# A change to a kernel

A Trainium2 kernel in raw Bass for eight cores. Each change is traced through the code before it is run; then its result is given, and at the end why.

## The inputs

From the reference program:

~~~python
D_MODEL = 1024
BATCH = 8
SEQ = 4096
DEPTH = 1
MEM_LEN = 256
HG_HEADS = 4
HG_KEY_DIM = 128
HG_VAL_DIM = 128
HG_KW = HG_HEADS * HG_KEY_DIM
HG_VW = HG_HEADS * HG_VAL_DIM
HG_CHUNK = 64
ATT_Q_HEADS = 8
ATT_KV_HEADS = 2
ATT_GROUP = ATT_Q_HEADS // ATT_KV_HEADS
ATT_HEAD_DIM = 64
ATT_QW = ATT_Q_HEADS * ATT_HEAD_DIM
ATT_KVW = ATT_KV_HEADS * ATT_HEAD_DIM
WINDOW = 128
ATT_BLOCK = 128
ROPE_THETA = 500000.0
ROT_DIM = ATT_HEAD_DIM // 4
MEM_HEADS = 4
MEM_HEAD_DIM = D_MODEL // MEM_HEADS
D_FF = 2816
CONV_WIDTH = 3
NORM_EPS = 1e-6
IN_SPLITS = (HG_KW, HG_KW, HG_KW, HG_VW, HG_VW, ATT_QW, ATT_KVW, ATT_KVW, D_MODEL, D_MODEL)
IN_COLS = sum(IN_SPLITS)
SPLIT_IDX = [int(c) for c in np.cumsum(IN_SPLITS)[:-1]]
def setup_inputs(seed: int = 0) -> dict:
    key = jax.random.key(seed)
    ks = jax.random.split(key, 24)
    def nrm(k, shape, scale):
        return jax.random.normal(k, shape, jnp.float32) * scale
    def gain(k, shape):
        return 1.0 + 0.02 * jax.random.normal(k, shape, jnp.float32)
    L, D = DEPTH, D_MODEL
    return {
        'x': nrm(ks[0], (BATCH, SEQ, D), 1.0),
        'mem': nrm(ks[1], (BATCH, MEM_LEN, D), 1.0),
        'positions': jnp.broadcast_to(jnp.arange(SEQ, dtype=jnp.int32), (BATCH, SEQ)),
        'norm_mix': gain(ks[2], (L, D)),
        'w_in': nrm(ks[3], (L, D, IN_COLS), D ** -0.5),
        'lower_bounds': nrm(ks[4], (2, L + 1, HG_KW), 0.5),
        'hg_norm': gain(ks[5], (L, HG_VW)),
        'attn_sink': nrm(ks[6], (L, ATT_Q_HEADS), 0.5),
        'w_br_rec': nrm(ks[7], (L, HG_VW, D), HG_VW ** -0.5),
        'w_br_att': nrm(ks[8], (L, ATT_QW, D), ATT_QW ** -0.5),
        'w_mix_out': nrm(ks[9], (L, D, D), D ** -0.5),
        'norm_mem': gain(ks[10], (L, D)),
        'norm_mem_kv': gain(ks[11], (L, D)),
        'w_mem_q': nrm(ks[12], (L, D, D), D ** -0.5),
        'w_mem_kv': nrm(ks[13], (L, D, 2 * D), D ** -0.5),
        'w_mem_o': nrm(ks[14], (L, D, D), D ** -0.5),
        'norm_ffn': gain(ks[15], (L, D)),
        'w_up': nrm(ks[16], (L, D, 2 * D_FF), D ** -0.5),
        'conv_w': nrm(ks[17], (L, CONV_WIDTH, D_FF), CONV_WIDTH ** -0.5),
        'conv_b': nrm(ks[18], (L, D_FF), 0.01),
        'w_down': nrm(ks[19], (L, D_FF, D), D_FF ** -0.5),
        'final_norm': gain(ks[20], (D,)),
    }
~~~

## The kernel

This version passes the check below. Parts that the changes do not touch are left out, as marked.

~~~python
import numpy as np
import concourse.bass as bass
import concourse.mybir as mybir
from concourse.bass_utils import run_bass_kernel_spmd
F32 = mybir.dt.float32
BF16 = mybir.dt.bfloat16
I32 = mybir.dt.int32
AF = mybir.ActivationFunctionType
ALU = mybir.AluOpType
D = 1024
KC = 8
T = 512
# ... lines 13 to 17 left out
DFF = 2816
JF = DFF // 128
# ... lines 20 to 28 left out
RING_A = [("fzf", 2), ("q", 4), ("gr", 2), ("mg", 12), ("wo", 4), ("mq", 4), ("mo", 4)]
RING_B = [("up", 22), ("dn", 11)]
GROUPS = [("fzf", "q", "gr"), ("mg", "wo"), ("mq", "mo"), ("up",), ("dn",)]
def wall_index():
# ... lines 33 to 40 left out
    for g, names in enumerate(GROUPS):
# ... lines 42 to 46 left out
        bounds.append(off)
# ... lines 48 to 60 left out
def build_wall(inp):
    w_in = inp["w_in"][0]
    segs = []
    def add(arr):
        segs.append(arr.reshape(128, -1))
# ... lines 66 to 81 left out
    wba = inp["w_br_att"][0].reshape(2, 4, 64, D).transpose(1, 0, 2, 3).reshape(512, D)
# ... lines 83 to 109 left out
def build_consts():
# ... lines 111 to 121 left out
        if r < 16:
            invf[pp, 0] = inv_freq[r % 8]
            phase_s[pp, 0] = np.pi if r < 8 else 0.0
    key = p[:, None]
    q = np.arange(128)[None, :]
    ones = np.ones((128, 128))
    arrs = [chunk & (s <= t), chunk & (s >= t), m01, invf, phase_c, phase_s,
            np.eye(128), ones / D, ones / 128, ones, key >= q, key <= q]
    return np.ascontiguousarray(np.concatenate([np.asarray(a, np.float32) for a in arrs], axis=1))
def offsets(table):
    index = {}
    off = 0
    for name, n in table:
        index[name] = (off, n)
        off += n
    return index, off
class Lane:
    def __init__(self, eng):
        self.e = eng
        self.passed = {}
    def wait_ge(self, sem, n):
        if n > self.passed.get(sem, 0):
            self.e.wait_ge(sem, n)
            self.passed[sem] = n
def stage_order(NT):
    order = [("n1S", 0), ("n1M", 0), ("nkS", 0), ("nkM", 0), ("an", 0)]
    for i in range(NT):
        y = [("sc", i - 1, p) for p in range(5)] if i else []
        for name in ("fz", "sc", "qr", "e1", "sc", "ir", "e2", "sc", "n1S", "kv", "an", "n1M", "e3", "sc", "kT", "sc", "mk"):
            if name == "sc":
                order += [y.pop(0)] if y else []
            elif name in ("n1S", "n1M", "an"):
# ... lines 154 to 185 stand in the diff
    nc = bass.Bass("TRN2", target_bir_lowering=False)
    NT = SEQ // T
    NBLK = SEQ // 128
    widx, wgroup, wcast0, wbounds, LTOT = wall_index()
    pidx, NPAR = offsets(PARAMS)
    cidx, NCON = offsets(CONSTS)
    bidx, NCONB = offsets(CONSTB)
    x_d = nc.dram_tensor("x", [128, KC, SEQ], F32, kind="ExternalInput").ap()
    mem_d = nc.dram_tensor("mem", [128, KC, MEM], F32, kind="ExternalInput").ap()
    pos_d = nc.dram_tensor("pos", [1, SEQ], I32, kind="ExternalInput").ap()
    wall_d = nc.dram_tensor("wall", [128, LTOT], F32, kind="ExternalInput").ap()
    par_d = nc.dram_tensor("par", [128, NPAR], F32, kind="ExternalInput").ap()
    con_d = nc.dram_tensor("con", [128, NCON + NCONB], F32, kind="ExternalInput").ap()
    out_d = nc.dram_tensor("out", [128, KC, SEQ], F32, kind="ExternalOutput").ap()
    wscr_d = nc.dram_tensor("wscr", [128, LTOT], BF16).ap()
    ob_d = nc.dram_tensor("obscr", [NBLK, 128, 512], F32).ap()
    nts_d = nc.dram_tensor("ntscr", [NT, 128, KC * T], BF16).ap()
    vs_d = nc.dram_tensor("vscr", [NT, 128, 4 * 512], BF16).ap()
    sqs_d = nc.dram_tensor("sqscr", [NT, 128, 4 * T], BF16).ap()
    rot_d = nc.dram_tensor("rotscr", [NT, 128, 2 * T], F32).ap()
    k_d = nc.dram_tensor("kscr", [128, SEQ], BF16).ap()
    VW = 66
    v_d = nc.dram_tensor("vvscr", [128, NBLK * 2 * VW], BF16).ap()
    def sb(name, shape, dt):
        return nc.alloc_sbuf_tensor("sb_" + name, shape, dt)
    con = sb("con", [128, NCON], F32)
    conb = sb("conb", [128, NCONB], BF16)
    par = sb("par", [128, NPAR], F32)
    cwh = sb("cwh", [128, 88], F32)
    sm = sb("sm", [128, 56], F32)
    hT = [sb(f"hT{i}", [128, KC, HWID], F32) for i in range(2)]
    nA = sb("nA", [128, KC, T], BF16)
    nF = sb("nF", [128, KC, T], BF16)
    XA = sb("XA", [128, 20, T], BF16)
    XF = sb("XF", [128, JF, T], BF16)
    LF = sb("LF", [128, 4, T + 4], F32)
    BQ = sb("BQ", [128, 4, T], F32)
    TH = sb("TH", [128, 4, T], F32)
# ... lines 224 to 228 left out
    Vm = sb("Vm", [128, 2, D], BF16)
# ... lines 230 to 233 left out
    U = sb("U", [128, 4, 128], F32)
    S16 = sb("S16", [128, 2, 4, 128], BF16)
    KTw = sb("KTw", [128, 6 * 128], BF16)
    Vw = sb("Vw", [128, 6, 2, VW], BF16)
    PT = sb("PT", [128, 6, 512], BF16)
    oatok = sb("oatok", [128, 2, 512], BF16)
    dsm = sb("dsm", [128, 2, 8], F32)
    la = sb("la", [128, 4, NCH], F32)
    lbt = sb("lbt", [128, 4, NCH], F32)
    lg = sb("lg", [128, 4, NCH], F32)
    gam = sb("gam", [128, 2, 4, NCH], F32)
    carry = sb("carry", [128, 2, 4], F32)
    gcar = sb("gcar", [128, JF, 2], F32)
    ucar = sb("ucar", [128, 2, JF], F32)
    bnd = sb("bnd", [128, 2, JF], F32)
    bt = sb("bt", [128, 2, JF], F32)
    actl = sb("actl", [128, JF], BF16)
    PS = [nc.alloc_psum_tensor(f"ps{i}", [128, 512], F32) for i in range(8)]
    sems = {}
    def S(name):
        if name not in sems:
            sems[name] = nc.alloc_semaphore("s_" + name)
        return sems[name]
    def cs(name):
        off, n = cidx[name]
        return con[:, off:off + n]
    def cb(name):
        off, n = bidx[name]
        return conb[:, off:off + n]
    def pr(name, a, b):
        off, _ = pidx[name]
        return par[:, off + a:off + b]
    OG, OA, QR = 8, 12, 16
    hp = lambda ti: hT[(ti + 1) % 2]
    nbuf = lambda idx: nA if idx % 2 == 0 else nF
    scan_home = lambda u: XF if u < 8 and u % 2 else XA
# ... lines 270 to 276 stand in the diff
    nM = XA[:, 12:16, :].rearrange("p a (b n) -> p (a b) n", b=2)
    MK = XA[:, 16:20, :].rearrange("p a n -> p (a n)")
    VAW = XF[:, 16:18, :].rearrange("p a n -> p (a n)")
    PTi = PT[:, :, :].bitcast(I32).rearrange("p (a b) n -> p a (b n)", b=2)
    PTf = PT[:, :, :].bitcast(F32).rearrange("p (a b) n -> p a (b n)", b=2)
    posi = oatok[:, :, :].bitcast(I32).rearrange("p a n -> p (a n)")
    order = stage_order(NT)
    where = {st: i for i, st in enumerate(order)}
    assert len(where) == len(order)
    norm_no = {}
    for st in order:
# ... lines 288 to 297 stand in the diff
        return 4 * (n - 1 if n < 64 else n - 2) + hd + 1
    def chunk_of(u, ci):
        return ci if u >= 8 else NCH - 1 - ci
    def pair_of(u, p):
        return p if u >= 8 else 3 - p
    sc_no, pt_no = {}, {}
    for a in range(NBLK):
        for kv in range(2):
            for s in range(3):
                if 0 <= a - 1 + s < NBLK:
                    sc_no[a, kv, s] = len(sc_no) + 1
                    if s != 1:
                        pt_no[a, kv, s] = len(pt_no) + 1
    blocks_of = lambda a: [s for s in range(3) if 0 <= a - 1 + s < NBLK]
    sc_end = lambda ti: sc_no[4 * ti + 3, 1, 2 if 4 * ti + 4 < NBLK else 1] if ti >= 0 else 0
    bank_of = {}
    loads = {"A": [], "B": []}
    freed = {"A": [], "B": []}
    nslots = {"A": NA, "B": NB}
    def pe_program():
        pe = Lane(nc.tensor)
        PE = nc.tensor
        at = {"pos": 0, "X": 0, "Y": 0}
        bank_free = {}
        def take(ring, key, sem, n):
            b = (4 if ring == "X" else 0) + at[ring] % 4
            at[ring] += 1
            if b in bank_free:
                pe.wait_ge(*bank_free[b])
            bank_free[b] = (sem, n)
            bank_of[key] = b
            return PS[b]
        def weights(ring, name, sem, n, pos=None):
            m = len(loads[ring])
            loads[ring].append(name)
            freed[ring].append((sem, n, at["pos"] if pos is None else pos))
# ... lines 334 to 343 left out
        def norm_M(kind, t):
            q = nq(kind, t)
            N = MEM if kind == "nk" else 1 if kind == "ep" else T
            ps = take("Y" if kind in ("fin", "ep") else "X", ("ms", q), S("rs"), 2 * q + 1)
            pe.wait_ge(S("conb"), 16)
            for k in range(KC):
                pe.wait_ge(S("sq"), 8 * q + k + 1)
                PE.matmul(ps[:, 0:N], cb("onesD"), squares_home(kind, k)[:, 0:N], start=(k == 0), stop=(k == KC - 1)).then_inc(S("msk"), 1)
        def fz(u):
# ... lines 353 to 356 left out
            for hd in range(4):
                if u < 8:
                    w, o, n, q = WR[:, 0:4096], hd * 1024, nbuf(u), nq("n1", u)
                else:
                    if hd % 2 == 0:
                        w = weights("A", f"fzf{hd // 2}", S("fz"), 4 * u + hd + 2)
                    o, n, q = hd % 2 * 1024, nA, None
                ps = take("X", ("fz", u, hd), S("th"), 4 * u + hd + 1)
                project(ps, w, o, lambda k: n[:, k, :], q=q).then_inc(S("fz"), 1)
# ... lines 366 to 393 left out
        def mk(i):
            pe.wait_ge(S("mkl"), 16 * (i + 1))
            pe.wait_ge(S("nrm"), 8 * nq("nk", 0) + 8)
# ... lines 397 to 406 left out
        def kT(u):
# ... lines 408 to 410 left out
            for half in range(2):
                ps = take("X", ("kT", u, half), S("ktok"), 2 * u + half + 1)
# ... lines 413 to 417 left out
                mm.then_inc(S("kT"), 1)
        def scan_out(u, p):
            pi, qt, v = pair_of(u, p), scan_home(u), vt_home(u)
            o_done = (S("obc"), 4 * u + p + 1) if u < 8 else (S("osum"), 4 * (u - 8) + p + 1)
            pso = take("Y" if u < 8 else "X", ("o", u, p), *o_done)
# ... lines 423 to 435 left out
        def sc(u, p):
# ... lines 437 to 440 left out
            ring = "Y" if u < 8 else "X"
# ... lines 442 to 453 left out
            for ci in (2 * p, 2 * p + 1):
                n = 8 * u + ci
                p0 = 64 * (chunk_of(u, ci) % 2)
                psU = take(ring, ("Up", n), S("U"), 4 * n + 4)
# ... lines 458 to 468 left out
        def gr(ti):
            for hd in range(4):
                if hd % 2 == 0:
                    w = weights("A", f"gr{hd // 2}", S("gr"), 4 * ti + hd + 2)
                ps = take("X", ("gr", ti, hd), S("sgr"), 4 * ti + hd + 1)
                project(ps, w, hd % 2 * 1024, lambda k: nA[:, k, :]).then_inc(S("gr"), 1)
        def att(ti, k, kvh):
# ... lines 476 to 490 left out
            if k <= 3:
# ... lines 492 to 494 left out
                for s in blocks_of(a):
                    ps = take("X", ("sc", a, kvh, s), S("pexp"), sc_no[a, kvh, s])
                    PE.matmul(ps[:, :].rearrange("p (h t) -> p h t", h=4), KTw[rows, (k + s) * 128:(k + s + 1) * 128],
                              XA[rows, QR:QR + 4, k * 128:(k + 1) * 128], start=True, stop=True).then_inc(S("sc"), 1)
# ... lines 499 to 506 left out
        def og1(ti):
# ... lines 508 to 512 left out
        def m(ti, j):
# ... lines 514 to 527 left out
            pe.wait_ge(S("og"), 4 * ti + 4)
# ... lines 529 to 532 left out
        def wo(ti, half):
            pe.wait_ge(S("mg"), 24 * ti + 24)
            for j in range(4 * half, 4 * half + 4):
                if j % 2 == 0:
                    w = weights("A", f"wo{j // 2}", S("wo"), 8 * ti + j + 2)
                ps = take("X", ("wo", 8 * ti + j), S("h1"), 8 * ti + j + 1)
                project(ps, w, j % 2 * 1024, lambda k: XA[:, k, :]).then_inc(S("wo"), 1)
        def mq(ti, half):
            for j in range(4 * half, 4 * half + 4):
                if j % 2 == 0:
                    w = weights("A", f"mq{j // 2}", S("mq"), 8 * ti + j + 2)
                ps = take("X", ("mq", 8 * ti + j), S("qm"), 8 * ti + j + 1)
                project(ps, w, j % 2 * 1024, lambda k: nA[:, k, :], q=nq("nm", ti)).then_inc(S("mq"), 1)
        def mh(ti, h):
# ... lines 547 to 568 left out
        def mo(ti, half):
            pe.wait_ge(S("om"), 8 * ti + 8)
            for j in range(4 * half, 4 * half + 4):
                if j % 2 == 0:
                    w = weights("A", f"mo{j // 2}", S("mo"), 8 * ti + j + 2)
                ps = take("X", ("mo", 8 * ti + j), S("h2"), 8 * ti + j + 1)
                project(ps, w, j % 2 * 1024, lambda k: XA[:, OG + k, :]).then_inc(S("mo"), 1)
        def up(ti, jf):
            i = JF * ti + jf
            w = weights("B", f"up{jf}", S("pg"), i + 1)
            ps = take("Y", ("pu", i), S("fx"), i + 1)
            project(ps, w, 0, lambda k: nF[:, k, :], q=nq("nf", ti)).then_inc(S("pu"), 1)
            ps = take("Y", ("pg", i), S("si"), i + 1)
            project(ps, w, 1024, lambda k: nF[:, k, :]).then_inc(S("pg"), 1)
        dnw = {}
        def down(tj, j, rhs, N, stage):
            ps = take("Y", ("dn", 8 * tj + j), S("h3"), 8 * tj + j + 1)
            for k in range(JF):
                f = j * JF + k
                if f % 16 == 0:
                    last = (f + 15) // JF
                    dnw["w"] = weights("B", f"dn{f // 16}", S("dn"), 8 * tj + last + 1, stage(last))
                mm = PE.matmul(ps[:, 0:N], dnw["w"][:, f % 16 * 128:f % 16 * 128 + 128], rhs(k), start=(k == 0), stop=(k == JF - 1))
            return mm
        def dn(ti, j):
            pe.wait_ge(S("fx"), JF * (ti + 1))
            down(ti, j, lambda k: XF[:, k, :], T, lambda jl: where["dn", ti, jl]).then_inc(S("dn"), 1)
        def ep(_):
            pe.wait_ge(S("actl"), 4)
            for j in range(8):
                down(NT, j, lambda k: actl[:, k:k + 1], 1, lambda jl: where["ep", 0]).then_inc(S("dn"), 1)
        stage = {"n1M": lambda t: norm_M("n1", t), "nkM": lambda t: norm_M("nk", t), "nmM": lambda t: norm_M("nm", t),
                 "nfM": lambda t: norm_M("nf", t), "finM": lambda t: norm_M("fin", t), "epM": lambda t: norm_M("ep", t),
                 "fz": fz, "qr": qr, "ir": ir, "kv": kv, "mk": mk, "kT": kT, "sc": sc, "q": q, "gr": gr, "at": att, "og1": og1,
                 "m": m, "wo": wo, "mq": mq, "mh": mh, "mo": mo, "up": up, "dn": dn, "ep": ep}
        for pos, st in enumerate(order):
            at["pos"] = pos
            if st[0] in stage:
                stage[st[0]](*st[1:])
    def act_program():
        ac = Lane(nc.scalar)
        act = nc.scalar.activation
        copy = nc.scalar.copy
        eps = sm[:, 48:49]
        def norm_S(kind, t):
            q = nq(kind, t)
            N = MEM if kind == "nk" else 1 if kind == "ep" else T
            ac.wait_ge(S("msk"), 8 * q)
            if kind == "n1":
                src, c0 = hT[t % 2], H0
                ac.wait_ge(S(f"xl{t % 2}"), 16 * (t // 2 + 1))
                ac.wait_ge(S("sqd"), 4 * t)
            elif kind == "nk":
                src, c0 = BQm, 0
# ... lines 623 to 634 stand in the diff
                    ac.wait_ge(ready[kind][0], ready[kind][1] + k + 1)
                act(squares_home(kind, k)[:, 0:N], src[:, k, c0:c0 + N], AF.Square).then_inc(S("sq"), 1)
        def norm_M(kind, t):
            q = nq(kind, t)
            N = MEM if kind == "nk" else 1 if kind == "ep" else T
            rs = RS[:, q % 2, 0:N]
            ac.wait_ge(S("msk"), 8 * q + 8)
            ac.wait_ge(S("nrm"), 8 * (q - 1))
            act(rs, PS[bank_of["ms", q]][:, 0:N], AF.Ln, bias=eps).then_inc(S("rs"), 1)
            ac.wait_ge(S("rs"), 2 * q + 1)
            act(rs, rs, AF.Exp, scale=-0.5).then_inc(S("rs"), 1)
        def an(idx):
            for s in range(2):
                ac.wait_ge(S("rp"), 11 * idx + 6 + 5 * s)
                act(rot[:, s, :], rot[:, s, :], AF.Sin).then_inc(S("sin"), 1)
        def fz(u):
# ... lines 651 to 657 stand in the diff
        def qr(u):
            for hd in range(4):
                ac.wait_ge(S("qr"), 4 * u + hd + 1)
                ac.wait_ge(S("sqd"), 4 * u + hd - 1)
                act(MG[:, hd % 2, :], PS[bank_of["qr", u, hd]][:, :], AF.Tanh, scale=0.5).then_inc(S("qs"), 1)
        def e1(u):
            d = 1 if u < 8 else 0
            ac.wait_ge(S("smv"), 4)
# ... lines 666 to 673 stand in the diff
                act(LF[:, hd, 1:T + 1], TH[:, hd, :], AF.Ln, scale=sm[:, 8 + c:9 + c], bias=sm[:, 16 + c:17 + c]).then_inc(S("lf"), 1)
        def e2(u):
            sign = 1.0 if u < 8 else -1.0
            ac.wait_ge(S("hv"), hv_base(u + 1))
            act(LF[:, :, 1:T + 1], BQ[:, :, :], AF.Exp, scale=sign).then_inc(S("ex"), 1)
            ac.wait_ge(S("ex"), 2 * u + 1)
            act(BQ[:, :, :], BQ[:, :, :], AF.Exp, scale=-sign).then_inc(S("ex"), 1)
            ac.wait_ge(S("lg"), 3 * u + 2)
            ac.wait_ge(S("U"), 32 * (u - 1))
            act(gam[:, u % 2], lg[:, :, :], AF.Exp).then_inc(S("gam"), 1)
        def ir(u):
            ac.wait_ge(S(f"vst{u % 2}"), 16 * (u // 2))
            ac.wait_ge(S("hgo"), 4 * (u - 1))
            v = vt_home(u)
            for blk in range(4):
                ac.wait_ge(S("ir"), 4 * u + blk + 1)
                copy(v[:, blk, :], PS[bank_of["ir", u, blk]][:, :]).then_inc(S("vt"), 1)
        def kv(u):
            ac.wait_ge(S("init"), 1)
            ac.wait_ge(S("vwst"), 16 * u)
            ac.wait_ge(S("va"), u + 1)
            copy(Vw[:, 0:4, :, 0:64], PS[bank_of["va", u]][:, :].rearrange("p (b g c) -> p b g c", b=4, g=2)).then_inc(S("vst"), 1)
        def mk(i):
            ac.wait_ge(S("mk"), i + 1)
            psr = PS[bank_of["mk", i]][:, :].rearrange("p (a b) -> p a b", a=2)
            if i < 4:
                copy(KmT[:, 2 * i:2 * i + 2, :], psr).then_inc(S("mkc"), 1)
            else:
                copy(Vm[:, :, 256 * (i - 4):256 * (i - 3)], psr).then_inc(S("mkc"), 1)
        def kT(u):
            ac.wait_ge(S("Up"), 8 * u)
            ac.wait_ge(S("ogm"), 4 * (u - 8))
            for half in range(2):
                ac.wait_ge(S("kT"), 2 * u + half + 1)
                psb = PS[bank_of["kT", u, half]][:, :].bitcast(BF16)
                copy(ktok[:, 2 * half:2 * half + 2, :], psb.rearrange("p (b n) -> p b n", b=2)).then_inc(S("ktok"), 1)
        def sc(u, p):
            if p < 4:
                for ci in (2 * p, 2 * p + 1):
# ... lines 713 to 718 left out
                    for hd in range(4):
                        ac.wait_ge(S("U"), 4 * (n - 1) + hd + 1)
                        act(S16[:, n % 2, hd, :], U[:, hd, :], AF.Copy, scale=gam[:, u % 2, hd, c:c + 1]).then_inc(S("s16"), 1)
# ... lines 722 to 726 left out
            if p > 0 and u >= 8:
# ... lines 728 to 730 left out
                act(ktok[:, p - 1, :], TH[:, p - 1, :], AF.Square).then_inc(S("ogq"), 1)
        def gr(ti):
            ac.wait_ge(S("ro"), 8 + 4 * ti + 4)
            for hd in range(4):
                ac.wait_ge(S("gr"), 4 * ti + hd + 1)
                act(MG[:, hd, :], PS[bank_of["gr", ti, hd]][:, :], AF.Tanh, scale=0.5).then_inc(S("grt"), 1)
        def att(ti, k, kvh):
            if k <= 3:
                a = 4 * ti + k
                ac.wait_ge(S("pv"), 2 * (a - 1) + kvh + 1)
                for s in blocks_of(a):
                    i = sc_no[a, kvh, s]
                    ac.wait_ge(S("sc"), i)
                    act(PT[:, kvh * 3 + s, :], PS[bank_of["sc", a, kvh, s]][:, :], AF.Exp, scale=0.125).then_inc(S("pexp"), 1)
            if kvh == 1 and k >= 2:
                a = 4 * ti + k - 2
                ac.wait_ge(S("mo"), 8 * ti)
# ... lines 748 to 750 left out
        def og1(ti):
# ... lines 752 to 761 left out
            for i, name in ((0, "mgr"), (1, "mga")):
                ac.wait_ge(S(name), e + 1)
                act(MG[:, 2 * (j % 2) + i, :], PS[bank_of[("gr_", "ga_")[i], e]][:, :], AF.Tanh, scale=0.5).then_inc(S("sgg"), 1)
        def mq(ti, half):
            ac.wait_ge(S("wo"), 8 * ti + 8)
            for j in range(4 * half, 4 * half + 4):
                ac.wait_ge(S("mq"), 8 * ti + j + 1)
                copy(XA[:, j, :], PS[bank_of["mq", 8 * ti + j]][:, :]).then_inc(S("qm"), 1)
        def mh(ti, h):
            if h == 4:
                return
            e = 4 * ti + h
            ac.wait_ge(S("og"), 4 * ti + 4)
            ac.wait_ge(S("mpv"), 2 * (e - 1))
            for mc in range(2):
                ac.wait_ge(S("mss"), 2 * e + mc + 1)
                act(XA[:, QR + 2 * (e % 2) + mc, :], PS[bank_of["mss", e, mc]][:, :], AF.Exp, scale=1.0 / 16).then_inc(S("mp"), 1)
        def gate(ti, jf):
            i = JF * ti + jf
            ac.wait_ge(S("cv"), 3 * i + 3)
            act(PS[bank_of["pg", i]][:, :], cF[:, i % 3, :], AF.Tanh).then_inc(S("gt"), 1)
        def up(ti, jf):
            i = JF * ti + jf
            if jf > 0:
                gate(ti, jf - 1)
            pu, pg = PS[bank_of["pu", i]], PS[bank_of["pg", i]]
            for b in range(3):
                ac.wait_ge(S(f"obst{b}"), 16 * len(range(b, 4 * NT, 3)))
            ac.wait_ge(S("init"), 1)
            ac.wait_ge(S("cwh"), 1)
            ac.wait_ge(S("bnd"), 4 * ti + 4)
            ac.wait_ge(S("fx"), i - 2)
            ac.wait_ge(S("pg"), i + 1)
# ... lines 795 to 803 stand in the diff
        ac.wait_ge(S("smv"), 1)
        act(sm[:, 0:8], sm[:, 32:40], AF.Tanh, scale=0.5).then_inc(S("lb"), 1)
        ac.wait_ge(S("par"), 16)
        act(sm[:, 24:32], pr("sink", 0, 8), AF.Exp).then_inc(S("lb"), 1)
        ac.wait_ge(S("init"), 1)
        stage = {"n1M": lambda t: norm_M("n1", t), "nkM": lambda t: norm_M("nk", t), "nmM": lambda t: norm_M("nm", t),
                 "nfM": lambda t: norm_M("nf", t), "finM": lambda t: norm_M("fin", t), "epM": lambda t: norm_M("ep", t),
# ... lines 811 to 817 stand in the diff
    def dve_program():
        ve = Lane(nc.vector)
        V = nc.vector
        tt, ts, stt = V.tensor_tensor, V.tensor_scalar, V.scalar_tensor_tensor
        tcopy = V.tensor_copy
        def norm_M(kind, t):
            q = nq(kind, t)
            N = MEM if kind == "nk" else 1 if kind == "ep" else T
            rs = RS[:, q % 2, 0:N]
            if kind == "n1":
                src, c0, g, dst = hT[t % 2], H0, "g_mix", nbuf(t)
                ve.wait_ge(S(f"nst{t % 2}"), 16 * (t // 2))
                ve.wait_ge(S("va"), t - 1)
            elif kind == "nk":
                src, c0, g, dst = BQm, 0, "g_memkv", nM
            elif kind == "nm":
                src, c0, g, dst = hp(t), H0, "g_mem", nA
                ve.wait_ge(S("mga"), 8 * t + 8)
            elif kind == "nf":
                src, c0, g, dst = hp(t), H0, "g_ffn", nF
                ve.wait_ge(S("va"), 8)
                ve.wait_ge(S("nst1"), 64)
                ve.wait_ge(S("pg"), JF * t)
            elif kind == "fin":
                src, c0, g = hp(t), H0 - 1, "g_fin"
                dst = src[:, :, c0:c0 + T]
                ve.wait_ge(S("h3"), 8 * t + 8)
            else:
                src, c0, g = hp(NT - 1), H0 + T - 1, "g_fin"
                dst = src[:, :, c0:c0 + 1]
                ve.wait_ge(S("h3"), 8 * NT + 8)
            ve.wait_ge(S("rs"), 2 * q + 2)
            for k in range(KC):
                stt(dst[:, k, 0:N], src[:, k, c0:c0 + N], pr(g, k, k + 1), rs, ALU.mult, ALU.mult).then_inc(S("nrm"), 1)
        def an(idx):
            pf, nint, nf = PTf[:, 0, :], PTi[:, 1, :], PTf[:, 2, :]
# ... lines 854 to 858 left out
            for s, ph in ((0, "phase_c"), (1, "phase_s")):
# ... lines 860 to 865 left out
                tcopy(nf, nint).then_inc(S("rp"), 1)
                ve.wait_ge(S("rp"), b + 3)
                stt(tb, nf, float(-2 * np.pi), tb, ALU.mult, ALU.add).then_inc(S("rp"), 1)
# ... lines 869 to 889 left out
        def e1(u):
            ve.wait_ge(S("qt"), 4 * u)
            ve.wait_ge(S("osum"), 4 * (u - 8))
            ve.wait_ge(S("nrm"), 8 * nq("nk", 0) + 8)
# ... lines 894 to 927 left out
        def e3(u):
# ... lines 929 to 933 left out
            for hd in range(4):
                stt(home[:, 4 + hd, :], TH[:, hd, :], -1.0, LF[:, hd, 1:T + 1], ALU.add, ALU.mult).then_inc(S("kt"), 1)
# ... lines 936 to 943 left out
        def sc(u, p):
            if p > 0 and u >= 8:
# ... lines 946 to 949 left out
                tt(TH[:, p - 1, :], PS[bank_of["o", u, p - 1]][:, :], BQ[:, p - 1, :], ALU.add).then_inc(S("osum"), 1)
# ... lines 951 to 959 left out
            for ci in (2 * p, 2 * p + 1):
# ... lines 961 to 964 left out
                for hd in range(4):
                    if n in (0, 64):
                        ve.wait_ge(S("s16"), s16_count(n - 1, 3) if n else 0)
                        ve.wait_ge(S("U"), 4 * (n - 1) + hd + 1)
                        tcopy(U[:, hd, :], psU[:, hd * 128:(hd + 1) * 128]).then_inc(S("U"), 1)
                    else:
                        ve.wait_ge(S("s16"), s16_count(n, hd))
                        ve.wait_ge(S("U"), 4 * (n - 1) + hd + 1)
                        stt(U[:, hd, :], U[:, hd, :], gam[:, u % 2, hd, c:c + 1], psU[:, hd * 128:(hd + 1) * 128], ALU.mult, ALU.add).then_inc(S("U"), 1)
        def q(ti, half):
            if ti:
                ve.wait_ge(S("rold"), 16 * ti)
            else:
                ve.wait_ge(S("sqd"), 32)
                ve.wait_ge(S("msk"), 8 * nq("n1", NT - 1) + 8)
# ... lines 980 to 985 left out
        def gr(ti):
            ve.wait_ge(S("sc"), sc_end(ti))
            for hd in range(4):
                ve.wait_ge(S("grt"), 4 * ti + hd + 1)
                stt(XA[:, QR + hd, :], MG[:, hd, :], 1.0, PS[bank_of["gr", ti, hd]][:, :], ALU.add, ALU.mult).then_inc(S("sgr"), 1)
        def att(ti, k, kvh):
# ... lines 992 to 1014 left out
        def og1(ti):
            ve.wait_ge(S("ogs"), 5 * ti + 5)
            ve.wait_ge(S("osum"), 4 * ti + 4)
            tt(TH[:, :, :], TH[:, :, :], LF[:, :, 0:T], ALU.mult).then_inc(S("zz"), 1)
        def og2(ti):
            ve.wait_ge(S("zz"), ti + 1)
            ve.wait_ge(S("sgr"), 4 * ti + 4)
            ve.wait_ge(S("mo"), 8 * ti)
            for hd in range(4):
                stt(XA[:, OG + hd, :].rearrange("p (b n) -> p b n", b=4), TH[:, :, hd * 128:(hd + 1) * 128], sm[:, 49 + hd:50 + hd],
                    XA[:, QR + hd, :].rearrange("p (b n) -> p b n", b=4), ALU.mult, ALU.mult).then_inc(S("og"), 1)
        def m(ti, j):
            e = 8 * ti + j
            ve.wait_ge(S("hgo"), 4 * (8 + ti) + 4)
            for i, (n, y) in enumerate((("yr", "yr"), ("ya", "ya"))):
# ... lines 1030 to 1035 left out
        def wo(ti, half):
# ... lines 1037 to 1041 left out
            for j in range(4 * half, 4 * half + 4):
                ve.wait_ge(S("wo"), 8 * ti + j + 1)
                stt(h[:, j, H0:H0 + T], PS[bank_of["wo", 8 * ti + j]][:, :], 0.5, h[:, j, H0:H0 + T], ALU.mult, ALU.add).then_inc(S("h1"), 1)
        def mh(ti, h):
# ... lines 1046 to 1058 left out
        def mo(ti, half):
            h = hp(ti)
            ve.wait_ge(S("h1"), 8 * ti + 8)
            for j in range(4 * half, 4 * half + 4):
                ve.wait_ge(S("mo"), 8 * ti + j + 1)
                tt(h[:, j, H0:H0 + T], h[:, j, H0:H0 + T], PS[bank_of["mo", 8 * ti + j]][:, :], ALU.add).then_inc(S("h2"), 1)
        def edges(ti):
            w0, w1 = cwh[:, 0:22], cwh[:, 22:44]
            ve.wait_ge(S("cwh"), 1)
            ve.wait_ge(S("init"), 1)
            ve.wait_ge(S("c0"), JF * ti)
            ve.wait_ge(S("cv"), 3 * JF * ti)
            ve.wait_ge(S("bnd"), 4 * ti)
            tt(bnd[:, 1, :], gcar[:, :, 1], w0, ALU.mult).then_inc(S("bnd"), 1)
            tt(bt[:, 0, :], gcar[:, :, 0], w0, ALU.mult).then_inc(S("bnd"), 1)
            tt(bt[:, 1, :], gcar[:, :, 1], w1, ALU.mult).then_inc(S("bnd"), 1)
            ve.wait_ge(S("bnd"), 4 * ti + 3)
            tt(bnd[:, 0, :], bt[:, 0, :], bt[:, 1, :], ALU.add).then_inc(S("bnd"), 1)
        def product(ti, jf):
            i = JF * ti + jf
            cc = cF[:, i % 3, :]
            ve.wait_ge(S("dn"), 8 * ti)
            ve.wait_ge(S("gt"), i + 1)
            stt(cc, PS[bank_of["pg", i]][:, :], 1.0, cc, ALU.add, ALU.mult).then_inc(S("si"), 1)
            ve.wait_ge(S("si"), i + 1)
            tt(XF[:, jf, 0:1], cc[:, 0:1], ucar[:, (ti + 1) % 2, jf:jf + 1], ALU.mult)
            tt(XF[:, jf, 1:T], cc[:, 1:T], PS[bank_of["pu", i]][:, 0:T - 1], ALU.mult).then_inc(S("fx"), 1)
        def up(ti, jf):
            i = JF * ti + jf
            if jf == 0:
                edges(ti)
            else:
                product(ti, jf - 1)
            cc, pg = cF[:, i % 3, :], PS[bank_of["pg", i]]
            ve.wait_ge(S("bnd"), 4 * ti + 4)
            ve.wait_ge(S("c0"), i + 1)
            tt(cc[:, 0:2], cc[:, 0:2], bnd[:, :, jf], ALU.add).then_inc(S("cv"), 1)
            ve.wait_ge(S("cv"), 3 * i + 1)
# ... lines 1097 to 1106 stand in the diff
            w = h[:, j, H0 - 1:H0 + T - 1]
            tt(w, w, PS[bank_of["dn", 8 * ti + j]][:, :], ALU.add).then_inc(S("h3"), 1)
        def ep(_):
            edges(NT)
            ve.wait_ge(S("bnd"), 4 * NT + 4)
            tt(bt[:, 0, :], bnd[:, 0, :], cwh[:, 66:88], ALU.add).then_inc(S("actl"), 1)
            tcopy(bnd[:, 1, :], ucar[:, (NT - 1) % 2, :]).then_inc(S("actl"), 1)
            ve.wait_ge(S("actt"), 1)
            ve.wait_ge(S("actl"), 2)
            stt(bnd[:, 0, :], bt[:, 1, :], 1.0, bt[:, 0, :], ALU.add, ALU.mult).then_inc(S("actl"), 1)
            ve.wait_ge(S("actl"), 3)
            tt(actl[:], bnd[:, 0, :], bnd[:, 1, :], ALU.mult).then_inc(S("actl"), 1)
            h = hp(NT - 1)
            for j in range(8):
                ve.wait_ge(S("dn"), 8 * NT + j + 1)
                w = h[:, j, H0 + T - 1:H0 + T]
                tt(w, w, PS[bank_of["dn", 8 * NT + j]][:, 0:1], ALU.add).then_inc(S("h3"), 1)
        ve.wait_ge(S("par"), 16)
        lbr = pr("lb_raw", 0, 16).rearrange("p (d s h) -> p d s h", d=2, s=2)
        tt(sm[:, 32:40].rearrange("p (d h) -> p d h", d=2), lbr[:, :, 0, :], lbr[:, :, 1, :], ALU.subtract).then_inc(S("smv"), 1)
        ve.wait_ge(S("lb"), 1)
        ts(sm[:, 8:16], sm[:, 0:8], -0.25, 0.25, ALU.mult, ALU.add).then_inc(S("smv"), 1)
        ts(sm[:, 16:24], sm[:, 0:8], 0.25, 0.75, ALU.mult, ALU.add).then_inc(S("smv"), 1)
        ve.wait_ge(S("smv"), 3)
        ts(sm[:, 40:48], sm[:, 8:16], float(-0.5 * 128 ** -0.5), None, ALU.mult).then_inc(S("smv"), 1)
        ts(sm[:, 49:53], pr("hgn", 0, 4), 0.5, None, ALU.mult)
        ts(cwh[:], pr("conv", 0, 88), 0.5, None, ALU.mult).then_inc(S("cwh"), 1)
        ve.wait_ge(S("smv"), 4)
        ve.wait_ge(S("cwh"), 1)
        ve.wait_ge(S("con"), 16)
        ve.wait_ge(S("init"), 1)
# ... lines 1138 to 1144 stand in the diff
    def pool_program():
        po = Lane(nc.gpsimd)
        G = nc.gpsimd
        dma = G.dma_start
        casts = [[(a, min(a + CAST, g1)) for a in range(g0, g1, CAST)] for g0, g1 in zip([wcast0] + wbounds, wbounds)]
        todo = [(g, a, b) for g, part in enumerate(casts) for a, b in part]
        def direct(name, n, dst):
            dma(out=dst, in_=wall_d[:, widx[name]:widx[name] + n]).then_inc(S(f"w_{name}"), 16)
        def some_casts(n):
            for _ in range(min(n, len(todo))):
                g, a, b = todo.pop(0)
                dma(out=wscr_d[:, a:b], in_=wall_d[:, a:b]).then_inc(S(f"wall{g}"), 16)
        def mk_load(i):
            po.wait_ge(S("mk"), i)
            dma(out=MK, in_=wall_d[:, widx[f"mk{i}"]:widx[f"mk{i}"] + PIECE]).then_inc(S("mkl"), 16)
        def mk(i):
            if i + 1 < NT:
                mk_load(i + 1)
                some_casts(5)
            else:
                some_casts(len(todo))
                n_load(0)
                po.wait_ge(S("hgo"), 28)
                v_load(0)
                sq_load(0)
                kv_load(0)
                x_load(1)
        def n_load(ti):
            po.wait_ge(S("nst0"), 64)
            po.wait_ge(S("nst1"), 64)
            po.wait_ge(S("va"), 8)
            po.wait_ge(S("mq"), 8 * ti)
# ... lines 1177 to 1187 left out
        def kv_load(ti):
            po.wait_ge(S("kwst"), 16 * NT)
            po.wait_ge(S("vwst"), 16 * NT)
            po.wait_ge(S("sc"), sc_end(ti - 1))
# ... lines 1192 to 1196 left out
        def x_load(ti):
            if ti == 1:
                po.wait_ge(S("nrm"), 8 * nq("n1", NT - 2) + 8)
            else:
                po.wait_ge(S(f"st{(ti + 1) % 2}"), 16 * (ti // 2))
                po.wait_ge(S("hcar"), ti - 1)
            dma(out=hp(ti)[:, :, H0:H0 + T], in_=x_d[:, :, ti * T:(ti + 1) * T]).then_inc(S(f"xp{(ti + 1) % 2}"), 16)
        def halo(ti):
            if ti + 1 < NT:
                po.wait_ge(S("h2"), 8 * ti + 8)
                if ti > 0:
                    po.wait_ge(S(f"st{ti % 2}"), 16 * ((ti - 1) // 2 + 1))
                G.tensor_copy(hp(ti + 1)[:, :, H0 - 1:H0], hp(ti)[:, :, H0 + T - 1:H0 + T]).then_inc(S("hcar"), 1)
        def finM(t):
            po.wait_ge(S("nrm"), 8 * nq("fin", t) + 8)
            s = 1 if t == 0 else 0
            e = 31 if t == NT - 1 else 0
            dma(out=out_d[:, :, t * T - 1 + s:(t + 1) * T - 1 - e], in_=hp(t)[:, :, H0 - 1 + s:H0 + T - 1 - e]).then_inc(S(f"st{(t + 1) % 2}"), 16)
# ... lines 1215 to 1217 left out
        def epM(_):
            po.wait_ge(S("nrm"), 8 * nq("ep", 0) + 8)
# ... lines 1220 to 1223 left out
        def kT(u):
# ... lines 1225 to 1235 left out
        def att(ti, k, kvh):
            if k == 5 and ti + 1 < NT:
                kv_load(ti + 1)
        def sc(u, p):
            if u >= 8 and p == 4 and u + 1 < 2 * NT:
                v_load(u - 7)
        def mq(ti, half):
            if half == 1 and ti + 1 < NT:
                n_load(ti + 1)
        def mh(ti, h):
            if h == 4 and ti + 1 < NT:
                sq_load(ti + 1)
        def nfM(ti):
# ... lines 1249 to 1264 left out
        stage = {"mk": mk, "finM": finM, "epM": epM, "kT": kT, "q": q, "at": att, "sc": sc, "mq": mq, "mh": mh, "nfM": nfM}
        for st in order:
            if st[0] in stage:
                stage[st[0]](*st[1:])
    def sp_program():
# ... lines 1270 to 1272 left out
        first = {"A": [("fz", 32, ("fz", 7)), ("fz", 32, ("fz", 7)), ("qr", 32, ("qr", 7)), ("qr", 32, ("qr", 7))],
                 "B": [("ir", 32, ("ir", 7)), ("ir", 32, ("ir", 7)), ("qa", 16, ("kv", 7))]}
        for ring in ("A", "B"):
            for m, name in enumerate(loads[ring]):
                if m < nslots[ring]:
                    s, n, st = first[ring][m]
                    free = (S(s), n, where[st])
                else:
                    free = freed[ring][m - nslots[ring]]
                at_stage.setdefault(free[2], []).append((ring, m, name, free))
# ... lines 1283 to 1297 left out
        def n1M(idx):
            sp.wait_ge(S("nrm"), 8 * nq("n1", idx) + 8)
# ... lines 1300 to 1321 left out
        def sc(u, p):
# ... lines 1323 to 1332 left out
        stage = {"n1M": n1M, "an": an, "qr": qr, "ir": ir, "kv": kv, "sc": sc}
        for pos, st in enumerate(order):
            if st[0] in stage:
                stage[st[0]](*st[1:])
# ... lines 1337 to 1348 left out
def finish_host(out):
    return np.ascontiguousarray(out.transpose(2, 1, 0)).reshape(out.shape[2], D)
def kernel(**inputs):
    inp = {k: np.asarray(v) for k, v in inputs.items()}
    x = inp["x"].astype(np.float32, copy=False)
    B, SEQ, _ = x.shape
# ... lines 1355 to 1360 left out
    for b in range(B):
        in_maps.append({
# ... lines 1363 to 1369 left out
~~~

## The check

Each version is built for the chip and then run in the instruction-level simulator with its race detector on. The run must end, and the outputs must be finite and agree with the reference within bounds. A version can fail by a data race, a semaphore race, a deadlock, NaN or inf, wrong values, a read of memory that it has not written, or a refusal by the build. The simulator fills memory that was never written with NaN and refuses most reads of bytes that still belong to an earlier tile.

## Change 1, to the kernel above

~~~diff
--- before.py
+++ after.py
@@ -154,32 +154,29 @@
                 order += [(name, i + 1)] if i + 1 < NT else []
             else:
                 order.append((name, i))
-    for ti in range(NT + 1):
+    down = lambda ti: [("dn", ti, j) for j in range(8)] if ti >= 0 else []
+    ups = lambda ti: [("up", ti, j) for j in range(JF)] if ti >= 0 else []
+    for ti in range(NT):
         u = NT + ti
-        if ti == 0:
-            y = [("sc", NT - 1, p) for p in range(5)]
-        else:
-            y = [("up", ti - 1, j) for j in range(JF)] + [("dn", ti - 1, j) for j in range(8)]
-        if ti >= 2:
-            order.append(("finS", ti - 2))
-        if ti == NT:
-            order += [y.pop(0), ("finM", ti - 2)] + y
-            break
+        tokens = {"D": down(ti - 2) if ti else [("sc", NT - 1, p) for p in range(5)], "U": ups(ti - 1)}
         at = lambda k, kv: ("at", ti, k, kv)
-        stages = [("fz", u), ("finM", ti - 2), "Y", ("q", ti, 0), "Y", ("e1", u), ("q", ti, 1), "Y", ("e2", u), at(0, 0), "Y",
-                  at(0, 1), ("e3", u), "Y", at(1, 0), at(1, 1), "Y", ("kT", u), at(2, 0), "Y", ("sc", u, 0), at(2, 1), "Y",
-                  at(3, 0), ("sc", u, 1), "Y", at(3, 1), "Y", ("sc", u, 2), at(4, 0), at(4, 1), "Y", ("gr", ti), at(5, 1),
-                  "Y", ("sc", u, 3), "Y", ("sc", u, 4), "Y", ("og1", ti), "Y", ("og2", ti), "Y", ("m", ti, 0), ("m", ti, 1),
-                  "Y", ("m", ti, 2), ("m", ti, 3), "Y", ("m", ti, 4), ("m", ti, 5), "Y", ("m", ti, 6), ("m", ti, 7), "Y",
-                  ("wo", ti, 0), ("wo", ti, 1), ("nmS", ti), "Y", ("nmM", ti), "Y", "Y", ("mq", ti, 0), ("mq", ti, 1), "Y",
-                  ("mh", ti, 0), ("mh", ti, 1), "Y", ("mh", ti, 2), "Y", ("mh", ti, 3), ("mh", ti, 4), "Y",
-                  ("mo", ti, 0), ("mo", ti, 1), ("nfS", ti), "Y", ("nfM", ti)]
+        stages = [("fz", u), ("nfM", ti - 1), ("uf", ti - 2), "D", ("q", ti, 0), "D", ("q", ti, 1), ("e1", u), "D", at(0, 0), ("e2", u),
+                  "D", at(0, 1), ("e3", u), "D", at(1, 0), "D", at(1, 1), ("kT", u), "D", at(2, 0), ("sc", u, 0), "D", at(2, 1),
+                  ("sc", u, 1), ("gr", ti), at(3, 0), ("sc", u, 2), "U", at(3, 1), ("sc", u, 3), "U", at(4, 0), ("sc", u, 4), "U",
+                  at(4, 1), at(5, 1), ("og1", ti), "U", ("og2", ti), ("finS", ti - 2), "U", ("m", ti, 0), ("finM", ti - 2), "U",
+                  ("m", ti, 1), "U", ("m", ti, 2), ("m", ti, 3), "U", ("m", ti, 4), ("m", ti, 5), "U", ("m", ti, 6), ("m", ti, 7), "U",
+                  ("wo", ti, 0), "U", ("wo", ti, 1), ("nmS", ti), "U", "U", ("nmM", ti), "U", "U", ("mq", ti, 0), "U", ("mq", ti, 1),
+                  "U", ("mh", ti, 0), ("mh", ti, 1), "U", ("mh", ti, 2), "U", ("mh", ti, 3), "U", ("mh", ti, 4), "U", ("mo", ti, 0),
+                  "U", "U", ("mo", ti, 1), ("nfS", ti)]
         for st in stages:
-            if st == "Y":
-                order += [y.pop(0)] if y else []
-            elif st[0] != "finM" or ti >= 2:
+            if isinstance(st, str):
+                order += [tokens[st].pop(0)] if tokens[st] else []
+            elif st[1] >= 0:
                 order.append(st)
-        order += y
+        assert not tokens["D"] and not tokens["U"]
+    y = ups(NT - 1)
+    order += [("nfM", NT - 1), ("uf", NT - 2)] + down(NT - 2) + y[:1] + [("finS", NT - 2)] + y[1:3] + [("finM", NT - 2)] + y[3:]
+    order += [("uf", NT - 1)] + down(NT - 1)
     order += [("finS", NT - 1), ("ep", 0), ("finM", NT - 1), ("epS", 0), ("epM", 0)]
     return order
 def build_program(SEQ):
@@ -270,7 +267,6 @@
     vt_home = lambda u: XF[:, 12:16, :] if u < 8 and u % 2 else vtok[:, :, :]
     sq_row = lambda u: 8 if u < 8 else 0
     chunks = lambda ap: ap.rearrange("p h (c s) -> p h c s", s=C)
-    THb = TH[:, :, :].bitcast(BF16).rearrange("p a (b n) -> p (a b) n", b=2)
     LFb = LF[:, :, :].bitcast(BF16).rearrange("p a (b n) -> p (a b) n", b=2)
     MGb = MG[:, :, :].bitcast(BF16).rearrange("p a (b n) -> p (a b) n", b=2)
     BQm = BQ[:, :, :].rearrange("p a (b n) -> p (a b) n", b=2)
@@ -288,10 +284,11 @@
         if st[0][-1] == "M":
             norm_no[st[0][:-1], st[1]] = len(norm_no)
     nq = lambda kind, t: norm_no[kind, t]
+    norms_before = {st: sum(s[0][-1] == "M" for s in order[:i]) for i, st in enumerate(order) if st[0] == "e1"}
     def squares_home(kind, k):
         if kind in ("n1", "nk"):
             return MGb[:, 4 + k, :] if k < 4 else XF[:, 14 + k, :]
-        return (LFb if kind in ("fin", "ep") else THb)[:, k, 0:T]
+        return LFb[:, k, 0:T]
     def hv_base(u):
         return 4 * u if u < 8 else 32 + 3 * (u - 8)
     def s16_count(n, hd):
@@ -623,12 +620,12 @@
                 ac.wait_ge(S("memld"), 16)
             elif kind == "fin":
                 src, c0 = hp(t), H0 - 1
-                ac.wait_ge(S("zz"), min(t + 2, NT))
+                ac.wait_ge(S("zz"), min(t + 3, NT))
             elif kind == "ep":
                 src, c0 = hp(NT - 1), H0 + T - 1
             else:
                 src, c0 = hp(t), H0
-                ac.wait_ge(S("og"), 4 * t + 4)
+                ac.wait_ge(S("zz"), t + 1)
             ready = {"nm": (S("h1"), 8 * t), "nf": (S("h2"), 8 * t), "fin": (S("h3"), 8 * t), "ep": (S("h3"), 8 * NT)}
             for k in range(KC):
                 if kind in ready:
@@ -651,7 +648,6 @@
             ac.wait_ge(S("kt"), 4 * u)
             if u > 8:
                 ac.wait_ge(S("og"), 4 * (u - 8))
-                ac.wait_ge(S("msk"), 8 * nq("nf", u - 9) + 8)
             for hd in range(4):
                 ac.wait_ge(S("fz"), 4 * u + hd + 1)
                 act(TH[:, hd, :], PS[bank_of["fz", u, hd]][:, :], AF.Tanh, scale=0.5).then_inc(S("th"), 1)
@@ -666,8 +662,8 @@
             ac.wait_ge(S("init"), 1)
             ac.wait_ge(S("kt"), 4 * u)
             ac.wait_ge(S("zz"), u - 8)
-            if u >= 10:
-                ac.wait_ge(S("msk"), 8 * nq("fin", u - 10) + 8)
+            if u >= 8:
+                ac.wait_ge(S("msk"), 8 * norms_before["e1", u])
             for hd in range(4):
                 c = d * 4 + hd
                 ac.wait_ge(S("th"), 4 * u + hd + 1)
@@ -795,9 +791,8 @@
             copy(ucar[:, ti % 2, jf:jf + 1], pu[:, T - 1:T])
             copy(gcar[:, jf, :], pg[:, T - 2:T])
             act(cF[:, i % 3, :], pg[:, :], AF.Identity, scale=cwh[:, 44 + jf:45 + jf], bias=cwh[:, 66 + jf:67 + jf]).then_inc(S("c0"), 1)
-        def dn(ti, j):
-            if j == 0:
-                gate(ti, JF - 1)
+        def uf(ti):
+            gate(ti, JF - 1)
         def ep(_):
             ac.wait_ge(S("actl"), 2)
             act(bt[:, 1, :], bt[:, 0, :], AF.Tanh).then_inc(S("actt"), 1)
@@ -811,7 +806,7 @@
                  "n1S": lambda t: norm_S("n1", t), "nkS": lambda t: norm_S("nk", t), "nmS": lambda t: norm_S("nm", t),
                  "nfS": lambda t: norm_S("nf", t), "finS": lambda t: norm_S("fin", t), "epS": lambda t: norm_S("ep", t),
                  "an": an, "fz": fz, "qr": qr, "e1": e1, "e2": e2, "ir": ir, "kv": kv, "mk": mk, "kT": kT, "sc": sc, "gr": gr,
-                 "at": att, "og1": og1, "m": m, "mq": mq, "mh": mh, "up": up, "dn": dn, "ep": ep}
+                 "at": att, "og1": og1, "m": m, "mq": mq, "mh": mh, "up": up, "uf": uf, "ep": ep}
         for st in order:
             if st[0] in stage:
                 stage[st[0]](*st[1:])
@@ -1097,10 +1092,11 @@
             stt(cc[:, 1:T], pg[:, 0:T - 1], cwh[:, 22 + jf:23 + jf], cc[:, 1:T], ALU.mult, ALU.add).then_inc(S("cv"), 1)
             ve.wait_ge(S("cv"), 3 * i + 2)
             stt(cc[:, 2:T], pg[:, 0:T - 2], cwh[:, jf:jf + 1], cc[:, 2:T], ALU.mult, ALU.add).then_inc(S("cv"), 1)
+        def uf(ti):
+            product(ti, JF - 1)
         def dn(ti, j):
             h = hp(ti)
             if j == 0:
-                product(ti, JF - 1)
                 ve.wait_ge(S("h2"), 8 * ti + 8)
                 ve.wait_ge(S("hcar"), ti)
             ve.wait_ge(S("dn"), 8 * ti + j + 1)
@@ -1138,7 +1134,7 @@
         stage = {"n1M": lambda t: norm_M("n1", t), "nkM": lambda t: norm_M("nk", t), "nmM": lambda t: norm_M("nm", t),
                  "nfM": lambda t: norm_M("nf", t), "finM": lambda t: norm_M("fin", t), "epM": lambda t: norm_M("ep", t),
                  "an": an, "qr": qr, "e1": e1, "e3": e3, "kv": kv, "sc": sc, "q": q, "gr": gr, "at": att, "og1": og1, "og2": og2,
-                 "m": m, "wo": wo, "mh": mh, "mo": mo, "up": up, "dn": dn, "ep": ep}
+                 "m": m, "wo": wo, "mh": mh, "mo": mo, "up": up, "uf": uf, "dn": dn, "ep": ep}
         for st in order:
             if st[0] in stage:
                 stage[st[0]](*st[1:])
~~~

### Trace

**Step 1. The hunks, in order.**
- `stage_order`: downs of tile ti-2 become `"D"` tokens and ups of tile ti-1 become `"U"` tokens. A stage `uf` is added, `nfM(ti-1)` moves behind `fz(u)`, `finS`/`finM(ti-2)` move around `m(ti,0)`, and `gr` moves from after `at(4,1)` to before `at(3,0)`. The tail is rewritten. This order drives all engines and both PSUM rings.
- `THb` is removed.
- `norms_before` is added, and the nm/nf squares move from TH to LF.
- `norm_S`: `fin` waits `zz` at min(t+3, NT); nm/nf wait `zz` at t+1.
- ACT `fz`: the `msk` wait is removed.
- ACT `e1`: its `msk` wait now counts all earlier norms.
- ACT `dn` becomes `uf`, which calls `gate`; its stage table changes to match.
- DVE `uf` takes the last `product` out of `dn`; its stage table changes to match.

**Step 2. Token counts.** The `"D"` entries fall after `uf`, `q0`, `e1`, `e2`, `e3`, `at(1,0)`, `kT` and `sc0`, which makes 8. Eight downs fit, and so do the 5 `sc` tokens at ti = 0. The `"U"` entries run from after `sc(u,2)` to the pair after `mo(ti,0)` and total 23, against 22 ups. The new assert therefore holds. For ti = 0 and 1, `st[1] >= 0` drops `uf(-2)`, `uf(-1)`, `finM(-1)` and similar entries.

**Step 3. Last product and Y ring.** `product(ti, 21)` now sits in `uf(ti)`, two iterations after tile ti. Is it ahead of PE's `dn(ti, 0)`, which waits `fx` at `JF * (ti + 1)`? The list puts `("uf", ti - 2)` before the first `"D"`, and the tail puts `uf` before each `down`. ACT's `gate` is in the same stage and precedes nothing that it needs. With four Y banks, the third down reuses the bank of `pu` 21, freed by `fx` from that same `uf`. This closes.

**Step 4. The fin norm among the ups.** `finM(ti-2)` now takes a Y bank between up 4 and up 5. The takes run `pu4, pg4, ms, pu5, pg5`, so `pg5` reuses the bank of `pu4` and waits for its `fx`. That `fx` comes from `product(ti, jf - 1)` at the head of DVE's up-5 stage. It needs only the `gate` at the head of ACT's up-5 stage, which runs before ACT waits for `pg` of up 5. No cycle forms here.

**Step 5. XF reuse.** `product` for tile t waits `dn` at 8t, meaning every down of t-1. In iteration t+1 those downs are the `"D"` tokens and all precede the `"U"` tokens. The reader of XF finishes before it is overwritten.

**Step 6. The moved `gr`.** The new order reads `at(2, 1), "D"`-free `("sc", u, 1), ("gr", ti), at(3, 0), ("sc", u, 2), "U", at(3, 1)`; precisely, a `"D"` stands before `at(2,1)` and none stands between `sc(u,1)` and `gr`. DVE's `gr` writes `XA[:, QR + hd, :]`. The score matmuls read `XA[rows, QR:QR + 4, k * 128:(k + 1) * 128]`, so the gate overwrites the queries that block k = 3 still needs. Does a wait protect them? Yes: `ve.wait_ge(S("sc"), sc_end(ti))` comes first in DVE's `gr`, so this is no data race. The next question is whether that wait can be met.

**Step 7. The value awaited at ti = 0.** `sc_end(0)` is `sc_no[3, 1, 2]`. Block a = 0 has two neighbours for each of two kv heads, so 4 scores; blocks 1, 2 and 3 have 3 × 2 = 6 each. The value is 4 + 18 = 22. Before `gr`, PE has passed `at(0,*)`, `at(1,*)` and `at(2,*)`: 4 + 6 + 6 = 16 increments. The missing six come from `at(3,0)` (17 to 19) and `at(3,1)` (20 to 22), both after `gr`. DVE is therefore held at `gr` until PE has gone through `at(3,1)`.

**Step 8. Can PE get there?** PE's `gr` runs `for hd in range(4)` and takes `ps = take("X", ("gr", ti, hd), S("sgr"), 4 * ti + hd + 1)`. `take` walks banks 4 to 7 in rotation, so these four takes claim all four X banks, each to be freed by `sgr` 1, 2, 3 and 4. No other stage stands between `gr` and `at(3,0)`. There, `if k <= 3:` reaches `ps = take("X", ("sc", a, kvh, s), S("pexp"), sc_no[a, kvh, s])`. The next X take after `gr` lands on a bank held by `gr` hd 0, and `pe.wait_ge(*bank_free[b])` becomes a wait for `sgr` ≥ 1. If an omitted line of `att` takes from X earlier in that stage, the same bank and the same wait arise only sooner.

`sgr` is incremented by the `stt(XA[:, QR + hd, :], ...)` in DVE's `gr`, behind the wait for `sc` ≥ 22. PE waits for `sgr` = 1 while `sc` stands at 16; DVE waits for `sc` = 22 while `sgr` stands at 0. Neither can move.

**Step 9. Is there another way out?** Could DVE run `gr` elsewhere? Its driver walks `for st in order` and calls `stage[st[0]]`, and `gr` is in its table; it is one instruction stream, and the Trainium skill states that each engine has its own stream and meets the others only through semaphores. `Lane.wait_ge` drops a wait only if at least that value was already waited for on this lane; 22 for `sc` and 1 for `sgr` are first values in tile 0. ACT's `gr` fills `grt` but increments neither semaphore. In the old order `gr` followed `at(4,1)`, so all 22 scores were already issued by PE and the wait was always reachable. The knot is therefore new, and it occurs in the first tile.

**Step 10. Remaining places, briefly.** TH no longer holds squares, so the dropped `msk` wait in `fz` guards nothing there. LF squares of nm and nf start after `zz` at t+1, past the LF read in `og1`; `e1` waits for all earlier norms through `norms_before`, and `nfM(ti-1)` precedes `e1`. `finS(t)` waits `zz` at t+3, and in iteration t+2 `og1` precedes `finS`. For weights ring B, PE records loads in its own new order, so slot reuse stays consistent. Pool's `halo` and `x_load` call sites are partly omitted and are not judged.

**Step 11. Weighing.** The data orderings examined hold. The cycle of steps 7 and 8 depends on no timing: four X banks, four `gr` outputs, and a release that needs six score matmuls queued behind it. It is met in tile 0, before any up, down or output store. The forecast is a deadlock between the tensor and vector engines at `gr(0)` / `at(0, 3, 0)`.

Verdict before the run: it deadlocks (chance of passing: 3 in 100).

### Result

The version deadlocked.

~~~text
DeadlockException: Deadlock detected!
simulate(): machine quiescent with 5 timeline(s) still parked — deadlock:
  Core 0: DVE waits for PE, PE waits for DVE.
  Core 0: DVE is stuck at I-23636 (EventSemaphore, just before kernel.py:985): s_sc (Sem142) is 16 and must be >= 22. PE I-3210 (Matmult, kernel.py:494) would add 1, but comes 16 instructions after I-3194, where PE is stuck; 171 more instructions would add to it.
  Core 0: PE is stuck at I-3194 (EventSemaphore, just before kernel.py:485): s_sgr (Sem152) is 0 and must be >= 1. DVE I-23638 (TensorScalarPtr, kernel.py:985) would add 1, but comes 2 instructions after I-23636, where DVE is stuck; 31 more instructions would add to it.
  Core 0: SP is stuck at I-29713 (EventSemaphore, just before kernel.py:1287): s_mga (Sem156) is 0 and must be >= 1. PE I-3395 (Matmult, kernel.py:339) would add 1, but comes 201 instructions after I-3194, where PE is stuck; 63 more instructions would add to it.
  Core 0: PL is stuck at I-29348 (EventSemaphore, just before kernel.py:1178): s_hgo (Sem133) is 33 and must be >= 36. PE I-3232 (Matmult, kernel.py:431) would add 1, but comes 38 instructions after I-3194, where PE is stuck; 30 more instructions would add to it.
  Core 0: ACT is stuck at I-18033 (EventSemaphore, just before kernel.py:740): s_pv (Sem146) is 4 and must be >= 5. PE I-3208 (Matmult, kernel.py:485) would add 1, but comes 14 instructions after I-3194, where PE is stuck; 59 more instructions would add to it.
~~~

## Trying a fix

Steps 6 to 8 found this fault. DVE before line 985 has `s_sc` at 16 of 22; PE before line 485, in `at(3, 0)`, has `s_sgr` at 0 of 1. The moved `gr` set it off; a repair must place it behind `at(3, 1)`.

~~~diff
--- before.py
+++ after.py
@@ -163,5 +163,5 @@
         stages = [("fz", u), ("nfM", ti - 1), ("uf", ti - 2), "D", ("q", ti, 0), "D", ("q", ti, 1), ("e1", u), "D", at(0, 0), ("e2", u),
                   "D", at(0, 1), ("e3", u), "D", at(1, 0), "D", at(1, 1), ("kT", u), "D", at(2, 0), ("sc", u, 0), "D", at(2, 1),
-                  ("sc", u, 1), ("gr", ti), at(3, 0), ("sc", u, 2), "U", at(3, 1), ("sc", u, 3), "U", at(4, 0), ("sc", u, 4), "U",
+                  ("sc", u, 1), at(3, 0), ("sc", u, 2), "U", at(3, 1), ("gr", ti), ("sc", u, 3), "U", at(4, 0), ("sc", u, 4), "U",
                   at(4, 1), at(5, 1), ("og1", ti), "U", ("og2", ti), ("finS", ti - 2), "U", ("m", ti, 0), ("finM", ti - 2), "U",
                   ("m", ti, 1), "U", ("m", ti, 2), ("m", ti, 3), "U", ("m", ti, 4), ("m", ti, 5), "U", ("m", ti, 6), ("m", ti, 7), "U",
~~~

PE issues all 22 scores of tile 0 before its `gr` takes the four X banks, so DVE can pass the wait and release them; later tiles follow the same order. Token counts stay unchanged. The main risk is a second fault hidden until now: the deferred downs share the hidden-state buffers with Pool's partly omitted `halo` and `x_load` calls, and left-out lines may rely on the old order. A pass is likelier than not. Chance of passing: 66 in 100.

The patched version passed the check.

The patched version passed; it was not run on a chip. The patch cures the fault: it gives up the place before `at(3, 0)` but keeps `gr` ahead of `at(4, 0)`. A place behind `at(4, 1)`, as before the change, is another. The cause's "must place it behind `at(3, 1)`" holds only while DVE's `gr` writes over the queries in XA. The forecast for the patch rested in part on left-out lines, Pool's among them; the passing run, not the printed code, shows that they fit the new order. The other hunks passed together; no run tested one alone.

## Why change 1 failed

The rule is the code's own: `take` makes PE wait for the semaphore in `bank_free` before it reuses a bank, and DVE's `gr` waits for `sc_end(ti)`, while each engine runs its stream in order. Before the change the same wait and the same takes were harmless, because `gr` stood after `at(4, 1)`.

A chip would hang too (not run): these are real waits, and the debugging page of the Trainium skill names unsatisfiable semaphore waits as a hang cause.

The trace in hindsight. The forecast was right, and by the real cause. Steps 7 and 8 decided it, and their counts hold.

Step 4, "It needs only the `gate`": `product` also has `ve.wait_ge(S("dn"), 8 * ti)`; those downs stand earlier, so the closure holds.

Step 9, "drops a wait only if at least that value was already waited for": counts of 0 or less are dropped too, which touches neither 22 nor 1.

Step 8 hedged on left-out lines of `att`. The result settles that doubt: PE stopped at an earlier take in `at(3, 0)`, ahead of the score matmuls. Step 10 left Pool's partly omitted `halo` and `x_load` call sites unjudged. The failing run stops in tile 0 and does not settle them; the patched version leaves Pool's code as it is and passes.

To carry over. When a stage moves in an order shared by all engines, count for each of its waits how many increments are issued before its new place, and check whether the PSUM banks it takes block the instructions that supply the rest.
